# Adaptive-norm transformer block: convolution and attention mixer, then gated feed-forward

A Trainium2 kernel in Tile, and a series of changes to it. Each change is traced through the code, then its result is given.

The kernel normalizes and modulates the input, projects it into a 31-tap convolution branch and an eight-head attention branch, mixes both back, and runs a feed-forward layer by seven-product block multiplication. Each fp32 operand of `mm3` is split into a high and a low float32r part, and `mm3` adds three TensorE products per step into PSUM banks. VectorE, ScalarE and GpSimd do sums, scaling and evacuation; DMAs stage weights through the two-slot `wst` tags "raw", "whi" and "wlo", and intermediate results through DRAM tiles. The prologue follows the order in `SEQ`: while `ada_load`, `ada_sum` and `ada_turn` produce modulation columns, `h_t`, `h_scale`, `h_split` and `h_mm` use them to fill four `pg` accumulators. Tile derives every semaphore from the reads and writes, and a tile waits for a free slot of its tag at its first write.

## The inputs

The reference program's inputs, by name, type and shape:

~~~text
x: float32 [1, 1024, 1024]
c: float32 [1, 1024]
w_in: float32 [1, 1024, 2568]
b_f: float32 [1, 8]
conv_w: float32 [1, 31, 512]
conv_b: float32 [1, 512]
conv_ln_g: float32 [1, 512]
conv_ln_b: float32 [1, 512]
w_o: float32 [1, 1024, 1024]
w_ffn_in: float32 [1, 1024, 5632]
w_ffn_out: float32 [1, 2816, 1024]
mix_pre_g: float32 [1, 1024]
mix_post_g: float32 [1, 1024]
ffn_pre_g: float32 [1, 1024]
ffn_post_g: float32 [1, 1024]
ada_w: float32 [1, 1024, 6144]
ada_b: float32 [1, 6144]
~~~

## The kernel

This version passes the check below. Parts that the changes do not touch are left out, as marked.

~~~python
from contextlib import ExitStack
import concourse.bass as bass
import concourse.tile as tile
from concourse import mybir
from concourse.masks import make_identity
from concourse._compat import with_exitstack
F32 = mybir.dt.float32
F32R = mybir.dt.float32r
BF16 = mybir.dt.bfloat16
AF = mybir.ActivationFunctionType
ALU = mybir.AluOpType
PSUM = bass.MemoryType.PSUM
DRAM = bass.MemoryType.DRAM
P = 128
S = 1024
D = 1024
NK = D // P
NT = S // P
AW = 512
NH = 8
HD = 64
CK = 31
PAD = CK - 1
DFF = 2816
NF = DFF // P
# ... lines 26 to 29 left out
EPS = 1e-6
NEG = -1.0e30
SEQ = """c k X2 r X1 L0 Y2 X3 Y3 X0 L1 Y1 v L2 A0 A1 Y0 B0 T00 A2 B1 H00 T10 L3 W0 H10 A3 B2 T30 S00 T20 B3 S10 X7 W1 V0 V1 H20 H30 Y7 S30 M00 L4 S20 X6 X4 A4 M30 B4 Y6 X5 L5 T40 M10 H40 Y5 M20 Y4 T01 S40 H01 T41 M40 S01 H41 S41 A5 T11 L6 T21 L7 A6 H11 M01 T31 H21 M41 S21 B5 H31 S11 b T60 M21 S31 B6 T61 H60 M11 H61 T50 S60 H50 M31 T51 A7 M60 B7 S61 H51 S51 T70 H70 M61 S50 S70 T71 H71 M51 M50 M70 S71 M71 w"""
# ... lines 33 to 39 left out
):
# ... lines 41 to 48 left out
    def pool(name, bufs=1, side=None, space=None):
        kw = {}
        if space is not None:
            kw["space"] = space
        if side is not None:
            kw["side"] = side
        es = ExitStack()
        p = es.enter_context(tc.tile_pool(name=name, bufs=bufs, reuse_waits="tile", **kw))
        return p, es
    dram = ctx.enter_context(tc.tile_pool(name="dram", bufs=1, space=DRAM))
    mixC = dram.tile([D - AW, S], F32, name="mixC")
    mixA = dram.tile([2, AW, S], F32, name="mixA")
    ncum_d = dram.tile([NH, S], F32, name="ncum_d")
    x1_d = dram.tile([S, D], F32, name="x1_d")
    qk_d = dram.tile([4, 4, P, S], F32, name="qk_d")
    act_d = dram.tile([NF, P, S], F32, name="act_d")
    cst = ctx.enter_context(tc.tile_pool(name="cst", bufs=1))
    wst = ctx.enter_context(tc.tile_pool(name="wst", bufs=2))
    ident = cst.tile([P, P], F32, name="ident")
    make_identity(nc, ident)
    identr = cst.tile([P, P], F32R, name="identr")
    nc.vector.tensor_copy(identr, ident)
    maskr = cst.tile([P, P], F32R, name="maskr")
    onesf = cst.tile([P, P], F32, name="onesf")
    nc.vector.memset(onesf, 1.0)
    nhalf = cst.tile([P, 8], F32, name="nhalf")
    nc.vector.memset(nhalf, -0.5)
    g1b = cst.tile([P, D], F32, name="g1b")
    HF = [slice(0, 512), slice(512, 1024)]
    NV = 76
    C_MP, C_AB, C_FP, C_CB, C_LG, C_LB = 0, 8, 56, 64, 68, 72
    bfb = cst.tile([P, NH], F32, name="bfb")
    cw = cst.tile([P, 4, CK], F32, name="cw")
    vT = cst.tile([P, NV], F32, name="vT")
    ab1 = cst.tile([P, 48], F32, name="ab1")
    cact = cst.tile([P, NK], F32, name="cact")
    psT, psT_es = pool("psT", 1, space=PSUM)
    psI, psI_es = pool("psI", 1, space=PSUM)
    cvp, cvp_es = pool("cvp", 2, side="right")
    hTp, hTp_es = pool("hTp", 1, side="right")
    hTh = hTp.tile([P, NK, S], F32R, name="hTh")
    hTl = hTp.tile([P, NK, S], F32R, name="hTl")
    stp, stp_es = pool("stp", 2)
    def gbank(name):
        return psI.tile([P, 512], F32, tag="mm", name=name, bufs=5)
    def tbank(name):
        return psT.tile([P, 512], F32, tag="tr", name=name, bufs=2)
    cwr = stp.tile([CK, AW], F32, name="cwr", bufs=1)
    crow = stp.tile([NK, P], F32, name="crow", bufs=1)
    vrows = stp.tile([C_FP, P], F32, name="vrows", bufs=1)
    vrows2 = stp.tile([NV - C_FP, P], F32, name="vrows2", bufs=1)
    mask32 = stp.tile([P, P], F32, name="mask32", bufs=1)
    nc.gpsimd.memset(mask32, 0.0)
    nc.gpsimd.affine_select(
        out=mask32, in_=mask32, pattern=[[-1, P]], compare_op=ALU.is_ge,
        fill=NEG, base=0, channel_multiplier=1,
    )
    nc.gpsimd.tensor_copy(maskr, mask32)
    def c_load():
        nc.scalar.dma_start(crow, c[0].rearrange("(r q) -> r q", q=P))
        nc.scalar.activation(cact, onesf[:, :NK], AF.Silu)
    def c_act():
        pc = tbank("pc")
        nc.tensor.transpose(pc[:, :NK], crow, ident[:NK, :NK])
        nc.scalar.activation(cact, pc[:, :NK], AF.Silu)
    def rows(r0, n, src):
        d = vrows[r0 : r0 + n, :] if r0 < C_FP else vrows2[r0 - C_FP : r0 - C_FP + n, :]
        (nc.gpsimd if 0 else nc.scalar).dma_start(d, src[0].rearrange("(r q) -> r q", q=P))
    def rows_load():
        rows(C_MP, 8, mix_pre_g)
        rows(C_AB, 48, ada_b)
    def rows_turn():
        pv0 = tbank("pv0")
        nc.tensor.transpose(pv0[:, :C_FP], vrows, ident[:C_FP, :C_FP])
        nc.vector.tensor_copy(vT[:, :C_FP], pv0[:, :C_FP])
        nc.vector.tensor_scalar_add(ab1, vT[:, C_AB : C_AB + 48], 1.0)
# ... lines 125 to 132 left out
    def conv_turn():
        pv0 = tbank("pv0")
        nc.tensor.transpose(pv0[:, : NV - C_FP], vrows2, ident[: NV - C_FP, : NV - C_FP])
        nc.vector.tensor_copy(vT[:, C_FP:], pv0[:, : NV - C_FP])
        for cb in range(4):
            pt = tbank("ptc")
            nc.tensor.transpose(pt[:, :CK], cwr[:, cb * P : (cb + 1) * P], ident[:CK, :CK])
            nc.vector.tensor_copy(cw[:, cb, :], pt[:, :CK])
    xhat = stp.tile([P, NT, D], F32, name="xhat", bufs=1)
    ss = cst.tile([P, NT], F32, name="ss")
    rstd = cst.tile([P, NT], F32, name="rstd")
    def rstd_of(dst, src, n):
        nc.gpsimd.tensor_scalar(dst, src, 1.0 / n, EPS, ALU.mult, ALU.add)
        nc.gpsimd.tensor_tensor(dst, dst, nhalf[:, : dst.shape[-1]], ALU.pow)
    xts = {}
    def x_load(t):
        xt = xts[t] = stp.tile([P, D], F32, tag="xt", name="xt", bufs=3)
        nc.sync.dma_start(xt, xd[t * P : (t + 1) * P, :])
        jk = stp.tile([P, D], BF16, tag="jk", name="jk")
        nc.scalar.activation(jk, xt, AF.Square, accum_out=ss[:, t : t + 1])
        rstd_of(rstd[:, t : t + 1], ss[:, t : t + 1], D)
    def x_scale(t):
        xt = xts.pop(t)
        if str(t) in '124':
            nc.scalar.activation(xhat[:, t, :], xt, AF.Copy, scale=rstd[:, t : t + 1])
        else:
            nc.gpsimd.tensor_scalar(xhat[:, t, :], xt, rstd[:, t : t + 1], 0.0, ALU.mult, ALU.add)
    def ada_acc(w, acc):
        nc.vector.tensor_scalar_mul(acc, w[:, 0], cact[:, 0:1])
        for a in range(1, NK):
            nc.vector.scalar_tensor_tensor(acc, w[:, a], cact[:, a : a + 1], acc, ALU.mult, ALU.add)
    acol = cst.tile([P, 2, NK], F32, name="acol")
    bcol = cst.tile([P, 2, NK], F32, name="bcol")
    def ada_sc(dst, src, m, j, pre0):
        nc.vector.scalar_tensor_tensor(
            dst, src, ab1[:, m * 8 + j : m * 8 + j + 1], vT[:, pre0 + j : pre0 + j + 1], ALU.add, ALU.mult)
    def ada_sh(dst, src, m, j):
        nc.vector.tensor_tensor(dst, src, vT[:, C_AB + m * 8 + j : C_AB + m * 8 + j + 1], ALU.add)
    aw = {}
    def ada_load(j):
        w = aw[j] = stp.tile([P, NK, 2, P], F32, tag="adaw", name="adaw", bufs=3)
        for m in range(2):
            nc.sync.dma_start(w[:, :, m, :], ada_v[:, :, m * D + j * P : m * D + (j + 1) * P])
    aacc = {}
    def ada_sum(j):
        w, npe, na = aw[j], int('40100000'[j]), int('22212111'[j])
        acc = stp.tile([P, 2, 2, P], F32, tag="adac", name="adac", bufs=2)
        aacc[j] = acc, na
        for a in range(npe, NK):
            d = acc[:, (a - npe) % na]
            if a - npe < na:
                nc.vector.tensor_scalar_mul(d, w[:, a], cact[:, a : a + 1])
            else:
                nc.vector.scalar_tensor_tensor(d, w[:, a], cact[:, a : a + 1], d, ALU.mult, ALU.add)
    def ada_turn(j):
        acc, na = aacc.pop(j)
        w, npe = aw.pop(j), int('40100000'[j])
        pt = gbank("pada")
        for m in range(2):
            ops = [(w[:, a, m, :], cact[:, a : a + 1]) for a in range(npe)] + [
                (acc[:, z, m], onesf[:, 0:1]) for z in range(na)]
            for z, (st, mv) in enumerate(ops):
                nc.tensor.matmul(pt[:, m : m + 1], st, mv, start=z == 0, stop=z == len(ops) - 1)
        ada_sc(acol[:, 0, j : j + 1], pt[:, 1:2], 1, j, C_MP)
        ada_sh(bcol[:, 0, j : j + 1], pt[:, 0:1], 0, j)
    def ada_cols(pl, accs, engs):
        w = {}
        def load(i):
            if i < 2 * NK:
                m, j = 4 - i // NK, i % NK
                w[i] = pl.tile([P, NK, P], F32, tag="adaw", name="adaw2", bufs=3)
                (nc.scalar if 1 else nc.sync).dma_start(w[i], ada_v[:, :, m * D + j * P : m * D + (j + 1) * P])
# ... lines 205 to 225 left out
    def ada_cols_end(accs, pt):
        for i in range(2 * NK):
            nc.tensor.matmul(pt[:, i : i + 1], accs[i], onesf[:, 0:1], start=True, stop=True)
        ac, bc = acol[:, 1], bcol[:, 1]
        nc.vector.tensor_tensor(ac, pt[:, :NK], ab1[:, 4 * NK : 5 * NK], ALU.add)
        nc.vector.tensor_tensor(ac, ac, vT[:, C_FP : C_FP + NK], ALU.mult)
        nc.vector.tensor_tensor(bc, pt[:, NK : 2 * NK], vT[:, C_AB + 3 * NK : C_AB + 4 * NK], ALU.add)
    def ada_row(pl, m, gvec, dst, n, bank):
        for h in range(D // n):
            w = pl.tile([P, NK, n], F32, tag="adaw", name="adawr", bufs=2)
            c0 = m * D + h * n
            nc.sync.dma_start(w, ada_v[:, :, c0 : c0 + n])
            br = pl.tile([P, 2, n], F32, tag="adab", name="adab", bufs=1)
            nc.sync.dma_start(br[:, 0], ada_b[0:1, c0 : c0 + n].broadcast_to([P, n]))
            nc.sync.dma_start(br[:, 1], gvec[0:1, h * n : (h + 1) * n].broadcast_to([P, n]))
            yield
            acc = pl.tile([P, n], F32, tag="adac", name="adacr", bufs=2)
            ada_acc(w, acc)
            yield
            pt = bank("padar")
            nc.tensor.matmul(pt[:, :n], onesf, acc, start=True, stop=True)
            d = dst[:, h * n : (h + 1) * n]
            nc.vector.tensor_tensor(d, pt[:, :n], br[:, 0], ALU.add)
            nc.vector.tensor_tensor(d, d, br[:, 1], ALU.mult)
    WT = 4 * 264
    def split(raw, hi, lo, eng):
        nc.scalar.copy(hi, raw)
        eng.tensor_tensor(lo, raw, hi.bitcast(F32), ALU.subtract)
    def wload(src, a, n, eng, pl=None):
        if pl is None:
            raw = wst.tile([P, WT], F32, tag="raw", name="raw", bufs=2)
            hi = wst.tile([P, WT], F32R, tag="whi", name="whi", bufs=2)
            lo = wst.tile([P, WT], F32R, tag="wlo", name="wlo", bufs=2)
        else:
            raw, hi, lo = [
                pl.tile([P, a * n], dt, name=nm) for nm, dt in (("raw1", F32), ("whi1", F32R), ("wlo1", F32R))]
# ... lines 262 to 264 left out
        return v(hi), v(lo)
    def mm3(ps, sh, sl, mh, ml, first, last):
        nc.tensor.matmul(ps, sh, mh, start=first, stop=False)
        nc.tensor.matmul(ps, sh, ml, start=False, stop=False)
        nc.tensor.matmul(ps, sl, mh, start=False, stop=last)
    def rcopy(dst, src):
        nc.sync.dma_start(dst.bitcast(F32) if dst.dtype == F32R else dst,
                          src.bitcast(F32) if src.dtype == F32R else src)
    def wcol(col0):
        return wload(w_in_v[:, :, col0 : col0 + P], NK, P, WENG)
    def projmm(w, h):
        wh, wl = w
        pt = gbank("mm")
        for a in range(NK):
            mm3(pt, wh[:, a], wl[:, a], hTh[:, a, HF[h]], hTl[:, a, HF[h]], a == 0, a == NK - 1)
        return pt
    def pump(n):
        for _ in range(min(n, len(pool_work))):
            pool_work.pop(0)()
    ready = {}
    def ahead(key, f):
        if key not in ready:
            ready[key] = f()
# ... lines 288 to 299 left out
    def tick(us):
        due[0] += us
        while due[0] >= 1.36:
            due[0] -= 1.36
            pump(1)
    WENG = nc.gpsimd if 0 else nc.vector
    POOL_UNITS = [(int(z[0]), int(z[1])) for z in "00,01,11".split(",")]
    pool_work = []
    def conv_sig(sgs, pgate):
        sg = cvp.tile([P, 512], F32, tag="sg", name="sg", bufs=2)
        nc.scalar.activation(sg, pgate, AF.Sigmoid)
        sgs.append(sg)
    def conv_glu(u, h, pval, sg):
        nc.vector.tensor_tensor(u[:, PAD + h * 512 : PAD + (h + 1) * 512], pval, sg, ALU.mult)
    nu = [0]
    def conv_u():
        u = cvp.tile([P, PAD + S], F32, tag=f"u{nu[0]}", name="u", bufs=1)
        nu[0] += 1
        nc.vector.memset(u[:, :PAD], 0.0)
        return u
    cacc = {}
    def conv_unit(cb, h, u, eng, put):
        acc = cvp.tile([P, 512], F32, tag=f"ca{cb}{h}", name="cacc", bufs=1)
        cacc[cb, h] = acc
        ps = psI.tile([P, 512], F32, tag="cs", name="csum", bufs=1) if eng is nc.vector else None
        def tap(j):
            def f():
                w = cw[:, cb, j : j + 1]
                us = u[:, h * 512 + j : h * 512 + j + 512]
                if j == 0:
                    eng.tensor_scalar(
                        acc if ps is None else ps, us, w, vT[:, C_CB + cb : C_CB + cb + 1], ALU.mult, ALU.add)
                elif eng is nc.vector:
                    eng.scalar_tensor_tensor(ps if j < CK - 1 else acc, us, w, ps, ALU.mult, ALU.add)
                else:
                    tmp = cvp.tile([P, 512], F32, tag="ctmp", name="ctmp", bufs=2)
                    if 1:
                        nc.scalar.activation(tmp, us, AF.Copy, scale=w)
                    else:
                        eng.tensor_scalar(tmp, us, w, 0.0, ALU.mult, ALU.add)
                    eng.tensor_tensor(acc, acc, tmp, ALU.add)
            return f
        for j in range(CK):
            put(tap(j))
    def conv_taps(cb, u):
        for h in range(2):
            if (cb, h) in POOL_UNITS:
                conv_unit(cb, h, u, nc.gpsimd, pool_work.append)
            else:
                conv_unit(cb, h, u, nc.vector, later)
    def later(f, *a):
        with tc.high_priority(offset=-2000):
            f(*a)
    NG = 2
    g0, graw = {}, {}
    pg = [[gbank(f"pg{i}{h}") for h in range(2)] for i in range(NG)]
    def g_load(i):
        col0 = (CG0, CV0)[i]
        graw[i] = wst.tile([P, WT], F32, tag="raw", name="raw", bufs=2)
        nc.sync.dma_start(graw[i][:, :D].rearrange("p (a n) -> p a n", n=P), w_in_v[:, :, col0 : col0 + P])
    def g_split(i):
        raw = graw.pop(i)
        hi = wst.tile([P, WT], F32R, tag="whi", name="whi", bufs=2)
        lo = wst.tile([P, WT], F32R, tag="wlo", name="wlo", bufs=2)
        split(raw[:, :D], hi[:, :D], lo[:, :D], nc.gpsimd if str(i) in '8' else nc.vector)
        g0[i] = [t[:, :D].rearrange("p (a n) -> p a n", n=P) for t in (hi, lo)]
    tps = {}
    def h_t(a, h):
        pt = tps[a, h] = tbank("ptx")
        for t in range(4):
            nc.tensor.transpose(
                pt[:, t * P : (t + 1) * P], xhat[:, 4 * h + t, a * P : (a + 1) * P], ident)
    h32s = {}
    def h_scale(a, h):
        h32 = h32s[a, h] = stp.tile([P, 512], F32, tag="h32", name="h32", bufs=3)
        nc.scalar.activation(
            h32, tps.pop((a, h)), AF.Identity, bias=bcol[:, 0, a : a + 1], scale=acol[:, 0, a : a + 1])
    def h_split(a, h):
        split(h32s.pop((a, h)), hTh[:, a, HF[h]], hTl[:, a, HF[h]], nc.gpsimd)
    def h_mm(a, h):
        for i in range(NG):
            wh, wl = g0[i]
            mm3(pg[i][h], wh[:, a], wl[:, a], hTh[:, a, HF[h]], hTl[:, a, HF[h]], a == 0, a == NK - 1)
# ... lines 383 to 404 left out
    def vw(g, z):
        n = 256 + (0 if g else NH)
        def f():
            if z == 0:
                raw = wst.tile([P, WT], F32, tag="raw", name="raw", bufs=2)
                hi = wst.tile([P, WT], F32R, tag="whi", name="whi", bufs=2)
                lo = wst.tile([P, WT], F32R, tag="wlo", name="wlo", bufs=2)
            else:
                raw, hi, lo = [vxp.tile([P, 4 * n], dt, name=f"{nm}{g}")
                               for nm, dt in (("vraw", F32), ("vhi", F32R), ("vlo", F32R))]
            v = lambda t: t[:, : 4 * n].rearrange("p (a n) -> p a n", n=n)
            nc.sync.dma_start(v(raw)[:, :, :256], w_in_v[:, 4 * z : 4 * z + 4, V0 + g * 256 : V0 + (g + 1) * 256])
            if g == 0:
                nc.sync.dma_start(v(raw)[:, :, 256:], w_in_v[:, 4 * z : 4 * z + 4, F0 : F0 + NH])
            split(raw[:, : 4 * n], hi[:, : 4 * n], lo[:, : 4 * n], WENG)
            return v(hi), v(lo)
        return ("v", g, z), f
    def conv_tile(cb, nxt):
        sgs = []
        proj(CG0 + cb * P, lambda h, pt: conv_sig(sgs, pt), nxt=col(CV0 + cb * P))
        u = conv_u()
        proj(CV0 + cb * P, lambda h, pt: conv_glu(u, h, pt, sgs[h]), nxt=nxt)
        conv_taps(cb, u)
    vp, vp_es = pool("vp", 1)
    vv = vp.tile([P, NT, NH, 2, HD], F32R, name="vv")
# ... lines 430 to 438 left out
    ff = lsp.tile([P, NT, NH], F32, name="ff")
    zrow = lsp.tile([NH, 512], F32, name="zrow")
    nc.vector.memset(zrow, 0.0)
    def fgate():
        lt = lsp.tile([P, NT * NH], F32, name="lt")
        le = lsp.tile([P, NT * NH], F32, name="le")
        lu = lsp.tile([P, NT * NH], F32, name="lu")
        lw = lsp.tile([P, NT * NH], F32, name="lw")
# ... lines 447 to 457 left out
        ncum = lsp.tile([NH, S], F32, name="ncum")
# ... lines 459 to 498 left out
    A, B = slice(0, HD), slice(HD, P)
    ALLP = slice(0, P)
    def kq_tile(g, hd):
        z = hd % (2 if g == "q3" else 3)
        return qk_pools[2 * z if g == "q3" else z].tile([P, S], F32R, tag=f"{g}{z}", name=f"{g}_{hd}", bufs=1)
    def k_place(k2, e, th, tl, cs):
        hr = (A, B)[e]
        rcopy(k2[A, cs], (th, tl)[e][hr])
        rcopy(k2[B, cs], (tl, th)[e][hr])
    def q_place(q2, e, tq, cs):
        for dr in (A, B):
            rcopy(q2[dr, cs], tq[(A, B)[e]])
    heads = {}
    def kq(pr, after=lambda: None):
# ... lines 513 to 516 left out
        def kuse(h, pt):
            th = qkt.tile([P, 512], F32R, tag="th", name="th", bufs=1)
            tl = qkt.tile([P, 512], F32R, tag="tl", name="tl", bufs=1)
# ... lines 520 to 528 left out
        def quse(h, pt):
            tq = qkt.tile([P, 512], F32R, tag="tq", name="tq", bufs=1)
            nc.scalar.activation(tq, pt, AF.Copy, scale=0.125)
            ql = qkt.tile([P, 512], F32R, tag="tql", name="tql", bufs=1)
# ... lines 533 to 552 left out
    def conv_norm(t):
# ... lines 554 to 557 left out
        bs = lnp.tile([P, 6], F32, tag="bs", name="bs")
        nc.vector.bn_stats(bs, pt)
        mv = lnp.tile([P, 4], F32, tag="mv", name="mv")
# ... lines 561 to 563 left out
        xn = lnp.tile([P, 512], F32, tag="xn", name="xn", bufs=3)
        nc.vector.tensor_scalar(xn, pt, mv[:, 0:1], mv[:, 3:4], ALU.subtract, ALU.mult)
        return t, xn
    def conv_silu(t, xn):
        pm = tbank("ptm")
        m32 = lnp.tile([P, 4, P], F32, tag="m32", name="m32")
# ... lines 570 to 582 left out
    ASCH = [int(z) for z in "211222222200"]
    def ada_step2():
        n = ASCH.pop(0)
        for _ in range(n):
            next(ada2, None)
    def early_step():
        if not accs:
            pump(1000)
            for tag in ("sg", "sg", "ctmp", "ctmp"):
                t = cvp.tile([P, 512], F32, tag=tag, name="aacc", bufs=2)
                accs.extend(t[:, z * P : (z + 1) * P] for z in range(4))
        ada_step2()
# ... lines 595 to 599 left out
    LS = 2
    nt = [0]
    def nck_load(nck, hd, eng):
        eng.dma_start(nck, ncum_d[hd : hd + 1, :].broadcast_to([P, S]))
    def norm_step():
# ... lines 605 to 619 left out
    def nck0_tile():
        nck0.append(wst.tile([P, WT], F32, tag="raw", name="raw", bufs=2)[:, :S])
        return nck0[0]
# ... lines 623 to 631 left out
    if 1:
        warm = cst.tile([P, 1], F32, name="warm")
# ... lines 634 to 645 left out
    woh = wop.tile([P, NK, D], F32R, name="woh")
    wol = wop.tile([P, NK, D], F32R, name="wol")
    atp, atp_es = pool("atp", 2)
    NZ = 2
    zt = [[atp.tile([P, 512], F32R, name=f"z{g}{n}", bufs=1) for g in "hl"] for n in range(NZ)]
# ... lines 651 to 653 left out
    ones_n = cst.tile([P, 1], F32, name="ones_n")
    nc.gpsimd.memset(ones_n, -1.0)
    nks = {}
    RP = 1
    class Unit:
        def __init__(self, hd, j):
            self.hd, self.j = hd, j
            self.pms = []
            self.post = []
        def chunks(self):
# ... lines 664 to 666 left out
            for i in (2 * j, 2 * j + 1):
                W = (i + 1) * P
                qs = slice(i * P, (i + 1) * P)
                pm = atp.tile([P, 256 * (j + 1)], F32, tag=f"pm{j}", name="pm", bufs=int("2233"[j]))
                nm = atp.tile([P, 4], F32, tag="nm", name="nm", bufs=16)
                self.pms.append(pm)
                nch = (W + 511) // 512
                for z in range(nch):
# ... lines 675 to 679 left out
                    sp = psA.tile([P, 512], F32, tag="sp", name="sp", bufs=4)
# ... lines 681 to 687 left out
                    def red(sp=sp, pm=pm, nm=nm, c0=c0, wr=wr, z=z):
                        nc.vector.tensor_tensor_reduce(
                            out=pm[:, c0 : c0 + wr], in0=sp[:, :wr], in1=nck[:, c0 : c0 + wr],
                            scale=-1.0, scalar=(3.0e38 if z == 0 else nm[:, 0:1]),
                            op0=ALU.add, op1=ALU.min, accum_out=nm[:, z : z + 1])
                    def exp(pm=pm, nm=nm, W=W, nch=nch):
                        nc.scalar.activation(
                            pm[:, :W], pm[:, :W], AF.Exp, bias=nm[:, nch - 1 : nch], scale=-1.0,
                            accum_out=nm[:, 2:3])
                    def norm(pm=pm, nm=nm, W=W):
                        if RP:
                            nc.gpsimd.tensor_tensor(nm[:, 3:4], nm[:, 2:3], ones_n, ALU.pow)
                        else:
                            nc.vector.reciprocal(nm[:, 3:4], nm[:, 2:3])
                        nc.gpsimd.tensor_scalar(pm[:, :W], pm[:, :W], nm[:, 3:4], 0.0, ALU.mult, ALU.add)
                    yield mms, red, (exp if last else None), (norm if last else None)
        def groups(self):
            hd, j = self.hd, self.j
            self.pv = psA.tile([P, 512], F32, tag="pv", name="pv", bufs=2)
            for g in range(j + 1):
                yield Group(self, 2 * g)
        def out(self):
            hd, j, pv = self.hd, self.j, self.pv
            ao = atp.tile([P, 256], F32, tag="ao", name="ao", bufs=2)
            nc.scalar.copy(ao, pv[:, :256])
            def add():
                for z in range(2):
                    nc.sync.dma_start(
                        mixA[z, hd * HD : (hd + 1) * HD, j * 256 : (j + 1) * 256], ao[z * HD : (z + 1) * HD, :])
            return add
    nz = [0]
    class Group:
        def __init__(self, u, b0):
            self.u, self.b0 = u, b0
            self.diag = b0 == 2 * u.j
        def transposes(self):
# ... lines 724 to 734 left out
            else:
                self.hl = [atp.tile([P, 512], F32R, tag=g, name=g, bufs=4) for g in ("ph", "pl")]
            self.cols = slice(P if self.diag else 0, 512)
        def high(self):
            nc.scalar.copy(self.hl[0][:, self.cols], self.pt[:, self.cols])
        def low(self):
            cs = self.cols
            nc.vector.tensor_tensor(
                self.hl[1][:, cs], self.pt[:, cs], self.hl[0][:, cs].bitcast(F32), ALU.subtract)
# ... lines 744 to 759 left out
    def w_o_work():
        tags = "raw,whi,wlo".split(",")
        raws = []
        def load(i):
            if i < NK:
                n, c = divmod(i, NK // 2)
                raws.append(wst.tile([P, WT], F32, tag=tags[i % len(tags)], name="raw", bufs=2)[:, :D].rearrange("p (a n) -> p a n", n=512))
                (nc.sync, nc.scalar, nc.gpsimd)[2].dma_start(raws[i], w_o_v[:, 2 * c : 2 * c + 2, HF[n]])
# ... lines 768 to 775 left out
    def head_load(hd):
# ... lines 777 to 785 left out
        else:
            nks[hd] = atp.tile([P, S], F32, tag="nck", name="nck", bufs=2)
            nck_load(nks[hd], hd, nc.sync)
    def all_chunks():
        head_load(0)
        for u in units:
            if u.j == 0:
                head_load(u.hd + 1)
            yield from u.chunks()
    def all_groups():
        for u in units:
            yield from u.groups()
    HB = 8
# ... lines 799 to 805 left out
    PO, LP = 0, 2
    def pv_step():
        if len(pend) >= LP or (pend and g is None):
            p = pend.pop(0)
            p.products()
            if p.end:
                defer.append(p.u.out())
    NGR = 80
# ... lines 814 to 870 left out
    g2b = g2p.tile([P, D], F32, name="g2b")
    h2p, h2p_es = pool("h2p", 1)
    bop = {}
    def b_tiles(pl, ids):
        for i in ids:
            bop[i] = [pl.tile([P, 4, 512], F32R, name=f"b{i}{z}") for z in "hl"]
    b_tiles(h2p, (2, 4))
    bfp, bfp_es = pool("bfp", 1)
    bf = [[bfp.tile([P, 4, 512], F32, name=f"bf{k}{h}") for h in range(2)] for k in range(2)]
    b1 = bfp.tile([P, 4, 512], F32, name="b1")
    (b11, b12), (b21, b22) = bf
    def b_split(i, src):
        for a in range(4):
            split(src[:, a], bop[i][0][:, a], bop[i][1][:, a], nc.vector)
    def h2_t(xt, t):
        hh, cs = t // 4, slice(t % 4 * P, (t % 4 + 1) * P)
        for z in range(2):
# ... lines 888 to 891 left out
            for c in range(4):
                a = 4 * z + c
                dst, src = bf[z][hh][:, c, cs], pt[:, c * P : (c + 1) * P]
                sc, sh = acol[:, 1, a : a + 1], bcol[:, 1, a : a + 1]
                if t >= 7 and c % 2:
                    nc.vector.tensor_scalar(dst, src, sc, sh, ALU.mult, ALU.add)
                else:
                    nc.scalar.activation(dst, src, AF.Identity, bias=sh, scale=sc)
    def h2_sums(t):
        cs = slice(t % 4 * P, (t % 4 + 1) * P)
        e = nc.vector if str(t) in "67" else nc.gpsimd
        e.tensor_tensor(b1[:, :, cs], b11[:, :, cs], b22[:, :, cs], ALU.add)
        e.tensor_tensor(b21[:, :, cs], b21[:, :, cs], b22[:, :, cs], ALU.add)
        e = nc.vector if str(t) in "6" else nc.gpsimd
        e.tensor_tensor(b11[:, :, cs], b11[:, :, cs], b12[:, :, cs], ALU.add)
        e.tensor_tensor(b12[:, :, cs], b12[:, :, cs], b22[:, :, cs], ALU.subtract)
    yp, yp_es = pool("yp", 2)
    def fw_load(f):
        raws = []
        for c0 in (f * P, DFF + f * P):
            raw = wst.tile([P, WT], F32, tag="raw", name="raw", bufs=2)
            nc.sync.dma_start(raw[:, :D].rearrange("p (a n) -> p a n", n=P), w1_v[:, :, c0 : c0 + P])
            raws.append(raw)
        g, u = raws
        return {"11": g[:, :512], "12": g[:, 512:1024], "21": u[:, :512], "22": u[:, 512:1024]}
    AOPS = {1: ("11", ALU.add, "22"), 2: ("21", ALU.add, "22"), 3: ("11",), 4: ("22",),
            5: ("11", ALU.add, "12"), 6: ("21", ALU.subtract, "11"), 7: ("12", ALU.subtract, "22")}
    GROUPS = ((2, 4), (5, 1), (7, 3), (6,))
    fwp = {}
    def fw_tile(kind, ids):
        return fwp["l" if ids[0] == 2 else "r"].tile([P, 512 * len(ids)], F32R, name=f"fw{kind}{ids[0]}")
    def fw_operands(blk, ids):
        hi, lo = fw_tile("h", ids), fw_tile("l", ids)
        sm = None
        if any(len(AOPS[i]) == 3 for i in ids):
            sm = fwp["s"].tile([P, 1024], F32, tag="sm", name="sm", bufs=fwp["n"])
        srcs = []
        for z, i in enumerate(ids):
            o = AOPS[i]
            if len(o) == 3:
                d = sm[:, z * 512 : (z + 1) * 512]
                nc.gpsimd.tensor_tensor(d, blk[o[0]], blk[o[2]], o[1])
                srcs.append(d)
            else:
                srcs.append(blk[o[0]])
        if len(ids) == 2 and all(len(AOPS[i]) == 3 for i in ids):
            split(sm, hi, lo, nc.vector)
        else:
            for z in range(len(ids)):
                zs = slice(z * 512, (z + 1) * 512)
                split(srcs[z], hi[:, zs], lo[:, zs], nc.vector)
        return {i: (hi[:, z * 512 : (z + 1) * 512], lo[:, z * 512 : (z + 1) * 512]) for z, i in enumerate(ids)}
    def fw_all(f):
        blk = fw_load(f)
        ws = {}
        for ids in GROUPS[1 if f < NE else 0 :]:
            ws.update(fw_operands(blk, ids))
        return ws
    fw0, fw0_es = pool("fw0", 1)
    fwp.update(s=fw0, n=1)
    def early(f):
        u = fw0.tile([P, 1024], F32, tag="sm", name="u_e", bufs=1)
        hi, lo = [fw0.tile([P, 1024], F32R, name=f"e{z}{f}") for z in "hl"]
        nc.sync.dma_start(
            u.rearrange("p (a n) -> p a n", n=P), w1_v[:, :, DFF + f * P : DFF + (f + 1) * P])
        for z in (1, 0):
            zs = slice(z * 512, (z + 1) * 512)
            if z == 0:
                nc.gpsimd.tensor_tensor(u[:, zs], u[:, zs], u[:, 512:], ALU.add)
            split(u[:, zs], hi[:, zs], lo[:, zs], nc.vector)
        return {i: (hi[:, zs], lo[:, zs]) for i, zs in ((2, slice(0, 512)), (4, slice(512, 1024)))}
    def product(i, w):
        pt = psB.tile([P, 512], F32, tag="mm", name="mm", bufs=6)
        for a in range(4):
            cs = slice(a * P, (a + 1) * P)
            mm3(pt, w[0][:, cs], w[1][:, cs], bop[i][0][:, a], bop[i][1][:, a], a == 0, a == 3)
        return pt
    NE = 2
    first = []
    mixA_v = mixA.rearrange("z (a p) s -> z p a s", p=P)
    ss2 = cst.tile([P, NT, 4], F32, name="ss2")
    ss3 = cst.tile([P, 2], F32, name="ss3")
    def h2_tile(t, xt):
        h2_t(xt, t)
        if t == 3:
            with tc.high_priority(offset=-100):
                b_split(2, b11)
                for a in range(4):
                    nc.gpsimd.tensor_tensor(b1[:, a], b21[:, a], b11[:, a], ALU.subtract)
                b_split(4, b1)
        elif t > 3:
            h2_sums(t)
    def mix_load(t):
        ts_ = slice(t * P, (t + 1) * P)
        raw = wst.tile([P, WT], F32, tag="raw", name="raw", bufs=2)
        hi = wst.tile([P, WT], F32R, tag="whi", name="whi", bufs=2)
        lo = wst.tile([P, WT], F32R, tag="wlo", name="wlo", bufs=2)
        v = lambda t: t[:, :D].rearrange("p (a n) -> p a n", n=P)
        ml = wst.tile([P, WT], F32, tag="raw", name="raw", bufs=2)[:, :512].rearrange("p (a n) -> p a n", n=P)
        nc.sync.dma_start(ml, mixA_v[1, :, :, ts_])
        nc.sync.dma_start(v(raw)[:, :4], mixA_v[0, :, :, ts_])
        nc.sync.dma_start(v(raw)[:, 4:], mixC_v[:, :, ts_])
        (nc.vector if t in [int(z) for z in "0"] else nc.gpsimd).tensor_tensor(v(raw)[:, :4], v(raw)[:, :4], ml, ALU.add)
        split(raw[:, :D], hi[:, :D], lo[:, :D], WENG)
        return v(hi), v(lo)
    ew = []
    mx = {}
    done = []
    for t in range(NT):
        if t == 6:
            with tc.high_priority(offset=-100):
                ew.extend(early(f) for f in range(NE))
        mh, ml = mx.pop(t) if t in mx else mix_load(t)
        if 1 and t + 1 < NT:
            mx[t + 1] = mix_load(t + 1)
        xt = yp.tile([P, D], F32, tag="xt2", name="xt2", bufs=4)
        nc.sync.dma_start(xt, xd[t * P : (t + 1) * P, :])
        yt = yp.tile([P, D], F32, tag="yt", name="yt", bufs=2)
        pys = [psB.tile([P, 512], F32, tag="mm", name="py", bufs=6) for n in range(2)]
        for n in range(2):
            py = pys[n]
            for a in range(NK):
                if t == 0 and n == 1:
                    next(wo, None)
                mm3(py, mh[:, a], ml[:, a], woh[:, a, HF[n]], wol[:, a, HF[n]], a == 0, a == NK - 1)
            nc.scalar.activation(yt[:, HF[n]], py, AF.Square, accum_out=ss2[:, t, n : n + 1])
        nc.vector.tensor_tensor(ss2[:, t, 2:3], ss2[:, t, 0:1], ss2[:, t, 1:2], ALU.add)
        rstd_of(ss2[:, t, 3:4], ss2[:, t, 2:3], D)
        for n in range(2):
            nc.vector.scalar_tensor_tensor(
                yt[:, HF[n]], pys[n], ss2[:, t, 3:4], g1b[:, HF[n]], ALU.mult, ALU.mult)
        nc.vector.tensor_tensor(yt, yt, xt, ALU.add)
        nc.sync.dma_start(x1_d[t * P : (t + 1) * P, :], yt)
        nc.scalar.activation(xt, yt, AF.Square, accum_out=ss[:, t : t + 1])
        rstd_of(rstd[:, t : t + 1], ss[:, t : t + 1], D)
        (nc.vector if t == 7 else nc.gpsimd).tensor_scalar(xt, yt, rstd[:, t : t + 1], 0.0, ALU.mult, ALU.add)
        done.append((t, xt))
        if len(done) > 1:
            h2_tile(*done.pop(0))
    wop_es.close()
    h2q, h2q_es = pool("h2q", 1, side="right")
    b_tiles(h2q, (7, 1, 5))
    fwr, fwr_es = pool("fwr", 1, side="right")
    fwp["r"] = fwr
    for f in range(NE):
        ps = []
        for i in (2, 4):
            ps.append(product(i, ew[f][i]))
            if (f, i) == ((0, 2), (0, 4), (1, 2), (1, 4))[2]:
                h2_tile(*done.pop(0))
        first.append(ps)
    blk = fw_load(0)
    ws = {}
    with tc.high_priority(offset=-60):
        for ids in GROUPS[1:3]:
            ws.update(fw_operands(blk, ids))
    for i, src in ((5, b22), (1, b1), (7, b21)):
        b_split(i, src)
        if i == 1:
            ws.update(fw_operands(blk, GROUPS[3]))
    fw0_es.close()
    yp_es.close()
    h2r, h2r_es = pool("h2r", 1, side="right")
    b_tiles(h2r, (6, 3))
    fwe, fwe_es = pool("fwe", 1, side="right")
    add, sub = ALU.add, ALU.subtract
    tt = nc.vector.tensor_tensor
    def sums24(f, m, m4):
        m2, u0, p = [fwe.tile([P, 512], F32, tag=g, name=g, bufs=2) for g in ("m2", "u0", "p")]
        nc.scalar.copy(m2, m)
        tt(u0, m4, m2, add)
        if f < NE:
            nc.scalar.copy(p, m4)
            m4 = p
        return m2, u0, p, m4
    firsts = [sums24(f, *first[f]) for f in range(NE)]
    for i, src in ((3, b12), (6, b11)):
        b_split(i, src)
    bfp_es.close()
    fw, fw_es = pool("fw", 1)
    def ft(name, bufs=1):
        return fw.tile([P, 512], F32, tag=name, name=name, bufs=bufs)
    row2 = ada_row(fw, 5, ffn_post_g, g2b, 128, tbank)
    fwp.update(l=fw, s=fw, n=2)
    for _ in range(2):
        fw.tile([P, 1024], F32, tag="sm", name="sm", bufs=2)
    for g in ("g0", "g1", "y"):
        ft(g)
    def out_operands(k):
        d, w = [wst.tile([P, WT], F32, tag="raw", name="raw", bufs=2) for _ in range(2)]
        hi = wst.tile([P, WT], F32R, tag="whi", name="whi", bufs=2)
        lo = wst.tile([P, WT], F32R, tag="wlo", name="wlo", bufs=2)
        nc.sync.dma_start(d[:, :512], act_d[k, :, HF[0]])
        for z in range(2):
            nc.sync.dma_start(w[:, z * 512 : (z + 1) * 512], w2_v[:, z * (NF // 2) + k, HF[1]])
# ... lines 1087 to 1137 left out
    for b in ("a22", "b22"):
        for k in reversed(range(NH2)):
            otiles[b, k] = ob.tile([P, 512], F32, name=f"{b}{k}")
    def a_load(b, k):
# ... lines 1142 to 1144 left out
        else:
            t = op.tile([P, 512], F32, tag=f"a11{k}" if b == "11" else f"ax{k}", name="ablk", bufs=1)
        nc.sync.dma_start(t, act_d[z * NH2 + k, :, HF[r]])
        blocks["a" + b, k] = t
    def w2_load(b, k):
# ... lines 1150 to 1152 left out
        elif b == "11":
            t = op.tile([P, 512], F32, tag=f"b11{k}", name="bblk", bufs=1)
        else:
            t = op.tile([P, 512], F32, tag="bs", name="bblk", bufs=4)
        nc.sync.dma_start(t, w2_v[:, z * NH2 + k, HF[n]])
        blocks["b" + b, k] = t
    PRODS = (
# ... lines 1160 to 1168 left out
    def loads(i):
        if i < len(seq):
            pr, k = seq[i]
            for b in pr[3]:
                (a_load if b[0] == "a" else w2_load)(b[1:], k)
    def operand_sums(pr, k):
        _, ao, bo, _ = pr
        sm = None
        if len(ao) == 3 or len(bo) == 3:
            if pr[0] == 6 and k >= NH2 - 4:
                sm = op.tile([P, 512], F32, tag="bs", name="sm6", bufs=4)
            else:
                sm = wst.tile([P, WT], F32, tag="raw", name="raw", bufs=2)
# ... lines 1182 to 1199 left out
    def w2_sum(k):
        t = op.tile([P, 512], F32, name=f"bsum{k}", bufs=1)
        tt(t, blocks["b11", k], blocks["b12", k], add)
        blocks["bsum", k] = t
    def opmm(ps, t, hi, lo, first, last):
        ts_ = slice(t * P, (t + 1) * P)
        mm3(ps, hi[:, ts_], lo[:, ts_], hi[:, 512:1024], lo[:, 512:1024], first, last)
    def ctile(n, t):
        return op.tile([P, 512], F32, tag=f"c{n}{t}", name="c", bufs=1)
    def x1_load(t, pl, tag, bufs):
        x1 = pl.tile([P, D], F32, tag=tag, name="x1", bufs=bufs)
        nc.sync.dma_start(x1, x1_d[t * P : (t + 1) * P, :])
        return x1
    def sumsq(t, n, src):
        jk = op.tile([P, 512], BF16, tag="jk4", name="jk4", bufs=2)
        nc.scalar.activation(jk, src, AF.Square, accum_out=ss2[:, t, n : n + 1])
    def scaled(c, n, eng):
        eng.tensor_tensor(c, c, g2b[:, HF[n]], ALU.mult)
    def rms(t):
        nc.vector.tensor_tensor(ss2[:, t, 2:3], ss2[:, t, 0:1], ss2[:, t, 1:2], ALU.add)
        rstd_of(ss2[:, t, 3:4], ss2[:, t, 2:3], D)
    def finish(t, ys, x1):
        for n in range(2):
            nc.vector.scalar_tensor_tensor(
                ys[n], ys[n], ss2[:, t, 3:4], x1[:, HF[n]], ALU.mult, ALU.add)
            nc.sync.dma_start(outd[t * P : (t + 1) * P, HF[n]], ys[n])
    pend = []
    def evac(i, t, m):
        def q(f, *a, at=0):
            pend.append((at, lambda: f(*a)))
        def new(c, copy=True):
            C[c, t] = ctile(c, t)
            if copy:
                nc.scalar.copy(C[c, t], m)
        def acc(c, op=add):
            if op == add:
                tt(C[c, t], m, C[c, t], add)
            else:
                tt(C[c, t], C[c, t], m, sub)
# ... lines 1239 to 1250 left out
            def c1():
                acc(11, sub)
                sumsq(t, 0, C[11, t])
            def c2():
                acc(12)
                sumsq(t, 1, C[12, t])
            def c3():
                rms(t)
                for n in range(2):
                    scaled(C[11 + n, t], n, nc.gpsimd if n <= 0 else nc.vector)
            x1 = x1_load(t, op, "x1", 2) if t < 2 else None
            def c4():
                finish(t, (C[11, t], C[12, t]), x1 or x1_load(t, op, "x1", 2))
# ... lines 1264 to 1268 left out
            def c1():
                acc(21)
                sumsq(4 + t, 0, C[21, t])
# ... lines 1272 to 1274 left out
    PF = 4
    C = {}
    KL = 6
    n = len(seq)
    sums, ops, late = {}, {}, []
    def prep_sums(j):
        if j < n:
            sums[j] = operand_sums(*seq[j])
    def prep_split(j):
# ... lines 1284 to 1291 left out
        if pr[0] == 6 and k >= NH2 - KL + 2:
            hi, lo = [ol.tile([P, 1024], F32R, tag=f"{g}{k}", name=g, bufs=1) for g in ("hi", "lo")]
        else:
            hi = wst.tile([P, WT], F32R, tag="whi", name="whi", bufs=2)
            lo = wst.tile([P, WT], F32R, tag="wlo", name="wlo", bufs=2)
# ... lines 1297 to 1314 left out
    for j, (pr, k) in enumerate(seq):
        i = pr[0]
        if k == 0:
            m = [psC.tile([P, 512], F32, tag="o", name=f"m{t}", bufs=8) for t in range(4)]
# ... lines 1319 to 1336 left out
    def finish_part(t, n):
        ys = (C[21, t], y2[t])[n]
        nc.vector.scalar_tensor_tensor(
            ys, ys, ss2[:, 4 + t, 3:4], x1s[t][:, HF[n]], ALU.mult, ALU.add)
        nc.sync.dma_start(outd[(4 + t) * P : (5 + t) * P, HF[n]], ys)
    for t in range(3):
# ... lines 1343 to 1346 left out
        y2.append(op.tile([P, 512], F32, tag="bs", name="y2", bufs=4))
# ... lines 1348 to 1354 left out
    y2.append(op.tile([P, 512], F32, tag="bs", name="y2", bufs=4))
    c22, ts_, rs = C[22, 3], slice(3 * P, 4 * P), ss2[:, 7]
    jk = op.tile([P, 512], BF16, tag="jk4", name="jk4", bufs=2)
    banks = m[3], psC.tile([P, 512], F32, tag="o", name="mq", bufs=8)
# ... lines 1359 to 1381 left out
_INS = ["x", "c", "w_in", "b_f", "conv_w", "conv_b", "conv_ln_g", "conv_ln_b", "w_o",
        "w_ffn_in", "w_ffn_out", "mix_pre_g", "mix_post_g", "ffn_pre_g", "ffn_post_g",
        "ada_w", "ada_b"]
_OUTS = [((1, 1024, 1024), "float32")]
def kernel(**inputs):
# ... lines 1387 to 1393 left out
    for name in _INS:
        a = _np.ascontiguousarray(inputs[name])
        arrays[f"in_{name}_dram"] = a
        args.append(nc.dram_tensor(f"in_{name}_dram", a.shape, _mybir.dt.from_np(a.dtype), kind="ExternalInput").ap())
    for i, (shape, dtype) in enumerate(_OUTS):
        dt = _mybir.dt.from_np(_np.dtype(dtype))
        args.append(nc.dram_tensor(f"out_{i}_dram", shape, dt, kind="ExternalOutput").ap())
# ... lines 1401 to 1406 left out
~~~

## The check

Each version is built for the chip and then run in the instruction-level simulator with its race detector on. The run must end, and the outputs must be finite and agree with the reference within bounds. A version can fail by a data race (a PSUM bank conflict among them), a semaphore race, a deadlock, NaN or inf, wrong values, a read of memory that it has not written, or a refusal by the build. The simulator fills memory that was never written with NaN and refuses most reads of bytes that still belong to an earlier tile. Tile gives a tile its slot at its first write; tiles of one tag take their slots in the order in which the code first writes them, while other ready work may be reordered; a deadlock over slots is found when the kernel is built.

## Change 1, to the kernel above

~~~diff
--- before.py
+++ after.py
@@ -90,7 +90,7 @@
     hTl = hTp.tile([P, NK, S], F32R, name="hTl")
     stp, stp_es = pool("stp", 2)
     def gbank(name):
-        return psI.tile([P, 512], F32, tag="mm", name=name, bufs=5)
+        return psI.tile([P, 512], F32, tag="mm", name=name, bufs=4)
     def tbank(name):
         return psT.tile([P, 512], F32, tag="tr", name=name, bufs=2)
     cwr = stp.tile([CK, AW], F32, name="cwr", bufs=1)
~~~

The change lowers the slot count of the "mm" PSUM tag behind `gbank` from five to four. Two things are to be checked: whether every `pada` tile of `ada_turn` can get an "mm" slot while the four `pg` accumulators of `h_mm` are open, and whether the later `projmm` tiles can rotate through four slots with each released before its slot is next needed.

`SEQ` prints the prologue's order. Its one-digit steps `L`, `A`, `B` follow the data order of `ada_load`, `ada_sum`, `ada_turn`; its two-digit steps `T`, `H`, `S`, `M` follow that of `h_t`, `h_scale`, `h_split`, `h_mm`. `B0` to `B3` stand before `M00`, and each `pada` is free once `ada_sc` and `ada_sh` have read it. `M00` first writes `pg[0][0]` and `pg[1][0]`, `B4` borrows a third slot, and `M01` first writes `pg[0][1]` and `pg[1][1]`. Four of four slots are then held, and the `pada` of `B5` is next.

No `pg` slot can come free for it. `M50` and `M51` still have to accumulate into these banks. They read `hTh[:, 5]`, which `h_split` makes from the output of `h_scale`; `h_scale` reads column 5 of `acol`, which `ada_sc` in `B5` takes from that same `pada`. The circle is closed.

A `projmm` tile is filled and then read by a consumer such as `conv_sig`, so these tiles need no fifth slot of their own. They read every `hTh[:, a]`, so they queue behind the stuck `pada`, and the build ends in a deadlock.

Verdict: it deadlocks.

Result: the version deadlocked.

~~~text
DeadlockException: Deadlock detected!
Tile pada_455 (needed by I-456, InstMatmult from kernel.py::195) is waiting for a slot of tag 'mm' of pool 'psI' (bufs=4); all of that tag's slots are held by pg00_119, pg01_120, pg10_121, pg11_122.
Tile raw_747 (needed by I-750, InstDMACopy from kernel.py::262) is waiting for a slot of tag 'raw' (without tag= or offset=, a tile's tag is its name) of pool 'wst' (bufs=2); all of that tag's slots are held by raw_635, raw_666.
Tile whi_636 (needed by I-639, InstTensorCopy from kernel.py::252) is waiting for a slot of tag 'whi' (without tag= or offset=, a tile's tag is its name) of pool 'wst' (bufs=2); all of that tag's slots are held by whi_281, whi_285.
If the tiles on a line above must be live at the same time, raise bufs= for their tag or give some of them another tag.
[cut]
~~~

## Change 2, to the kernel above

~~~diff
--- before.py
+++ after.py
@@ -79,6 +79,8 @@
     C_MP, C_AB, C_FP, C_CB, C_LG, C_LB = 0, 8, 56, 64, 68, 72
     bfb = cst.tile([P, NH], F32, name="bfb")
     cw = cst.tile([P, 4, CK], F32, name="cw")
+    cwn = cst.tile([P, 4, CK // 2], F32, name="cwn")
+    cbn = cst.tile([P, 4], F32, name="cbn")
     vT = cst.tile([P, NV], F32, name="vT")
     ab1 = cst.tile([P, 48], F32, name="ab1")
     cact = cst.tile([P, NK], F32, name="cact")
@@ -90,14 +92,14 @@
     hTl = hTp.tile([P, NK, S], F32R, name="hTl")
     stp, stp_es = pool("stp", 2)
     def gbank(name):
-        return psI.tile([P, 512], F32, tag="mm", name=name, bufs=5)
+        return psI.tile([P, 512], F32, tag="mm", name=name, bufs=4)
     def tbank(name):
         return psT.tile([P, 512], F32, tag="tr", name=name, bufs=2)
     cwr = stp.tile([CK, AW], F32, name="cwr", bufs=1)
     crow = stp.tile([NK, P], F32, name="crow", bufs=1)
     vrows = stp.tile([C_FP, P], F32, name="vrows", bufs=1)
     vrows2 = stp.tile([NV - C_FP, P], F32, name="vrows2", bufs=1)
-    mask32 = stp.tile([P, P], F32, name="mask32", bufs=1)
+    mask32 = g1b[:, :P]
     nc.gpsimd.memset(mask32, 0.0)
     nc.gpsimd.affine_select(
         out=mask32, in_=mask32, pattern=[[-1, P]], compare_op=ALU.is_ge,
@@ -138,6 +140,9 @@
             pt = tbank("ptc")
             nc.tensor.transpose(pt[:, :CK], cwr[:, cb * P : (cb + 1) * P], ident[:CK, :CK])
             nc.vector.tensor_copy(cw[:, cb, :], pt[:, :CK])
+        nc.vector.scalar_tensor_tensor(
+            cwn, cw[:, :, 0 : CK - 1 : 2], -1.0, cw[:, :, 1::2], ALU.mult, ALU.subtract)
+        nc.vector.tensor_scalar(cbn, vT[:, C_CB : C_CB + 4], -2.0, 0.0, ALU.mult, ALU.add)
     xhat = stp.tile([P, NT, D], F32, name="xhat", bufs=1)
     ss = cst.tile([P, NT], F32, name="ss")
     rstd = cst.tile([P, NT], F32, name="rstd")
@@ -148,7 +153,7 @@
     def x_load(t):
         xt = xts[t] = stp.tile([P, D], F32, tag="xt", name="xt", bufs=3)
         nc.sync.dma_start(xt, xd[t * P : (t + 1) * P, :])
-        jk = stp.tile([P, D], BF16, tag="jk", name="jk")
+        jk = stp.tile([P, D], BF16, tag="jk", name="jk", bufs=1)
         nc.scalar.activation(jk, xt, AF.Square, accum_out=ss[:, t : t + 1])
         rstd_of(rstd[:, t : t + 1], ss[:, t : t + 1], D)
     def x_scale(t):
@@ -157,10 +162,12 @@
             nc.scalar.activation(xhat[:, t, :], xt, AF.Copy, scale=rstd[:, t : t + 1])
         else:
             nc.gpsimd.tensor_scalar(xhat[:, t, :], xt, rstd[:, t : t + 1], 0.0, ALU.mult, ALU.add)
-    def ada_acc(w, acc):
-        nc.vector.tensor_scalar_mul(acc, w[:, 0], cact[:, 0:1])
+    def ada_acc(w, acc, run=None):
+        run = acc if run is None else run
+        nc.vector.tensor_scalar_mul(run, w[:, 0], cact[:, 0:1])
         for a in range(1, NK):
-            nc.vector.scalar_tensor_tensor(acc, w[:, a], cact[:, a : a + 1], acc, ALU.mult, ALU.add)
+            nc.vector.scalar_tensor_tensor(
+                run if a < NK - 1 else acc, w[:, a], cact[:, a : a + 1], run, ALU.mult, ALU.add)
     acol = cst.tile([P, 2, NK], F32, name="acol")
     bcol = cst.tile([P, 2, NK], F32, name="bcol")
     def ada_sc(dst, src, m, j, pre0):
@@ -187,7 +194,7 @@
     def ada_turn(j):
         acc, na = aacc.pop(j)
         w, npe = aw.pop(j), int('40100000'[j])
-        pt = gbank("pada")
+        pt = psI.tile([P, 512], F32, tag="cs", name="pada", bufs=2)
         for m in range(2):
             ops = [(w[:, a, m, :], cact[:, a : a + 1]) for a in range(npe)] + [
                 (acc[:, z, m], onesf[:, 0:1]) for z in range(na)]
@@ -240,7 +247,7 @@
             nc.sync.dma_start(br[:, 1], gvec[0:1, h * n : (h + 1) * n].broadcast_to([P, n]))
             yield
             acc = pl.tile([P, n], F32, tag="adac", name="adacr", bufs=2)
-            ada_acc(w, acc)
+            ada_acc(w, acc, bank("adar")[:, :n])
             yield
             pt = bank("padar")
             nc.tensor.matmul(pt[:, :n], onesf, acc, start=True, stop=True)
@@ -321,7 +328,7 @@
     def conv_unit(cb, h, u, eng, put):
         acc = cvp.tile([P, 512], F32, tag=f"ca{cb}{h}", name="cacc", bufs=1)
         cacc[cb, h] = acc
-        ps = psI.tile([P, 512], F32, tag="cs", name="csum", bufs=1) if eng is nc.vector else None
+        ps = psI.tile([P, 512], F32, tag="cs", name="csum", bufs=2) if eng is nc.vector else None
         def tap(j):
             def f():
                 w = cw[:, cb, j : j + 1]
@@ -341,7 +348,37 @@
             return f
         for j in range(CK):
             put(tap(j))
+    def conv_pair(cb, u):
+        acc = cvp.tile([P, S], F32, tag=f"cq{cb}", name="cacc", bufs=1)
+        for h in range(2):
+            cacc[cb, h] = acc[:, HF[h]]
+        N, M = S // 2, CK // 2
+        pa, pb = [psI.tile([P, 512], F32, tag="cs", name="csum", bufs=2) for _ in range(2)]
+        sm = cvp.tile([P, N + M - 1], F32, tag="csm", name="csm", bufs=1)
+        bias = vT[:, C_CB + cb : C_CB + cb + 1]
+        w = lambda j: cw[:, cb, j : j + 1]
+        at = lambda j, n=N: u[:, j : j + 2 * n - 1 : 2]
+        v = nc.vector
+        later(v.tensor_scalar, pa, at(0), w(0), bias, ALU.mult, ALU.add)
+        for j in range(2, CK, 2):
+            later(v.scalar_tensor_tensor, pa, at(j), w(j), pa, ALU.mult, ALU.add)
+        later(v.tensor_scalar, pb, at(1), w(1), 0.0, ALU.mult, ALU.add)
+        for j in range(3, CK, 2):
+            later(v.scalar_tensor_tensor, pb if j < CK - 2 else acc[:, 0::2], at(j), w(j), pb, ALU.mult, ALU.add)
+        later(v.tensor_tensor, sm, at(1, N + M - 1), at(2, N + M - 1), ALU.add)
+        pb = pb[:, : N - 1]
+        later(v.scalar_tensor_tensor, pb, pa[:, 1:], cbn[:, cb : cb + 1], acc[:, 0 : S - 2 : 2], ALU.add, ALU.add)
+        later(v.tensor_tensor, acc[:, 0::2], pa, acc[:, 0::2], ALU.add)
+        for i in range(M):
+            later(v.scalar_tensor_tensor, pb, sm[:, i : i + N - 1], cwn[:, cb, i : i + 1], pb, ALU.mult, ALU.add)
+        later(v.scalar_tensor_tensor, acc[:, 1 : S - 1 : 2], sm[:, M : M + N - 1], w(CK - 1), pb, ALU.mult, ALU.subtract)
+        jk = cvp.tile([P, CK], F32, tag="cjk", name="cjk", bufs=1)
+        later(lambda: v.tensor_tensor_reduce(
+            out=jk, in0=u[:, S - 1 : S - 1 + CK], in1=cw[:, cb, :], scale=1.0, scalar=bias,
+            op0=ALU.mult, op1=ALU.add, accum_out=acc[:, S - 1 : S]))
     def conv_taps(cb, u):
+        if cb >= 2:
+            return conv_pair(cb, u)
         for h in range(2):
             if (cb, h) in POOL_UNITS:
                 conv_unit(cb, h, u, nc.gpsimd, pool_work.append)
~~~

The change computes conv blocks 2 and 3 by the paired-output `conv_pair`, regroups PSUM slots between "mm" and "cs", runs `ada_acc` through PSUM, and trims SBUF tiles. Two things are to be checked: whether `conv_pair` writes every element of `acc` with the full 31-tap sum and one bias, and whether `pada`, `csum`, `pa` and `pb` can share two "cs" slots without a wait cycle.

With `N = 512` and `M = 15`, `pa[n]` gets the bias and the 16 even taps of output 2n. Step `j = 29` leaves the 15 odd taps in `acc[:, 0::2]`, and adding `pa` completes the 512 even outputs. Before that, `pb` takes the even taps of 2n+2, the odd taps of 2n and, through `cbn`, minus one bias. The `cwn` steps subtract (w[2i]+w[2i+1])·(u[2n+2i+1]+u[2n+2i+2]). Subtracting `pb` from `sm` times `w(CK - 1)` cancels every shifted term, w[30]·u[2n+32] included, leaving 31 taps and one bias for odd outputs 1 to 1021. `tensor_tensor_reduce` writes output 1023 from `u`'s last 31 columns.

All "cs" tiles use `bufs=2`, and 4 + 2 + 2 banks make eight. The eight `pada` come first, because `u` of the later blocks needs all of `hTh`; `ada_sc` and `ada_sh` release each. `POOL_UNITS` leaves one `csum`, for (1, 0), followed by `pa`, `pb` of blocks 2 and 3. No holder's chain needs a later "cs" tile beyond its own pair, so each slot returns. The four `pg` fill "mm" with no `pada` behind them.

Verdict: it passes the check.

Result: the version passed the check.

## Change 3, on top of change 2

~~~diff
--- before.py
+++ after.py
@@ -184,13 +184,16 @@
     def ada_sum(j):
         w, npe, na = aw[j], int('40100000'[j]), int('22212111'[j])
         acc = stp.tile([P, 2, 2, P], F32, tag="adac", name="adac", bufs=2)
+        run = psI.tile([P, 512], F32, tag="cs", name="arun", bufs=2).rearrange("p (z m n) -> p z m n", z=2, m=2)
         aacc[j] = acc, na
         for a in range(npe, NK):
-            d = acc[:, (a - npe) % na]
+            z = (a - npe) % na
+            d = run[:, z]
             if a - npe < na:
                 nc.vector.tensor_scalar_mul(d, w[:, a], cact[:, a : a + 1])
             else:
-                nc.vector.scalar_tensor_tensor(d, w[:, a], cact[:, a : a + 1], d, ALU.mult, ALU.add)
+                nc.vector.scalar_tensor_tensor(
+                    d if a + na < NK else acc[:, z], w[:, a], cact[:, a : a + 1], d, ALU.mult, ALU.add)
     def ada_turn(j):
         acc, na = aacc.pop(j)
         w, npe = aw.pop(j), int('40100000'[j])
@@ -247,7 +250,7 @@
             nc.sync.dma_start(br[:, 1], gvec[0:1, h * n : (h + 1) * n].broadcast_to([P, n]))
             yield
             acc = pl.tile([P, n], F32, tag="adac", name="adacr", bufs=2)
-            ada_acc(w, acc, bank("adar")[:, :n])
+            ada_acc(w, acc)
             yield
             pt = bank("padar")
             nc.tensor.matmul(pt[:, :n], onesf, acc, start=True, stop=True)
~~~

The change runs the `ada_sum` chains in a PSUM tile `arun` of tag "cs" and returns `ada_row` to accumulating in SBUF. Two things are to be checked: whether `arun` and `pada` tiles, in the order of their first writes, always find one of the two "cs" slots released, and whether the last step of each chain alone writes the `acc[:, z]` that `ada_turn` reads.

In `SEQ` the `ada_sum` steps `A` and `ada_turn` steps `B` run A0 A1 B0 A2 B1 A3 B2 B3 A4 B4 A5 A6 B5 B6 A7 B7, which is the order of first writes of `arun` and `pada`. An `arun` ends when its chains land in `acc`. That needs `w`, loaded earlier in `SEQ`, and one of two "adac" slots, so `ada_turn(j - 2)` must have read its `acc`; B(j-2) stands before A(j) for every j from 2 to 7. A `pada` ends after `ada_sc` and `ada_sh`, and its `acc` comes from an earlier A. Every "cs" holder therefore waits only on steps ahead of it, and a slot always comes back, also at A5 A6.

A step writes `acc[:, z]` when `a + na` reaches 8: `a = 7` for one chain, `a = 6` and `a = 7` for two. With `j = 2` the chains are 1, 3, 5, 7 and 2, 4, 6, so step 6 ends the second. The shortest, at `j = 0`, are 4, 6 and 5, 7, so no chain ends at `tensor_scalar_mul`. Each `acc[:, z]` with `z` below `na` gets one complete write, and `ada_turn` reads exactly `range(na)`.

Verdict: it passes the check.

Result: the version passed the check.

## Change 4, to the kernel above

~~~diff
--- before.py
+++ after.py
@@ -90,14 +90,14 @@
     hTl = hTp.tile([P, NK, S], F32R, name="hTl")
     stp, stp_es = pool("stp", 2)
     def gbank(name):
-        return psI.tile([P, 512], F32, tag="mm", name=name, bufs=5)
+        return psI.tile([P, 512], F32, tag="mm", name=name, bufs=4)
     def tbank(name):
         return psT.tile([P, 512], F32, tag="tr", name=name, bufs=2)
     cwr = stp.tile([CK, AW], F32, name="cwr", bufs=1)
     crow = stp.tile([NK, P], F32, name="crow", bufs=1)
     vrows = stp.tile([C_FP, P], F32, name="vrows", bufs=1)
     vrows2 = stp.tile([NV - C_FP, P], F32, name="vrows2", bufs=1)
-    mask32 = stp.tile([P, P], F32, name="mask32", bufs=1)
+    mask32 = g1b[:, :P]
     nc.gpsimd.memset(mask32, 0.0)
     nc.gpsimd.affine_select(
         out=mask32, in_=mask32, pattern=[[-1, P]], compare_op=ALU.is_ge,
~~~

The change lowers the "mm" tag behind `gbank` from five slots to four and builds `mask32` inside `g1b` instead of its own tile. Two things are to be checked: whether each `pada` tile of `ada_turn` can get an "mm" slot while the four `pg` accumulators are open, and whether `maskr` is copied from `mask32` before anything else writes those columns of `g1b`.

`ada_turn` takes `pt = gbank("pada")`, and `h_mm` writes the four `pg` tiles of the same "mm" tag. `SEQ` orders them, with `B` for `ada_turn` and `M` for `h_mm`, each after the steps that feed it. `B0` to `B3` precede `M00`; `M00` opens `pg[0][0]` and `pg[1][0]`; `B4` uses a third slot and frees it after `ada_sh`; `M01` opens `pg[0][1]` and `pg[1][1]`. All four slots are held when `B5` comes to its first matmul.

The `pada` of `B5` then waits for a `pg` bank. Each `pg` bank still lacks its product of `a = 5`, from `M50` or `M51`. That product reads `hTh[:, 5]`, written by `h_split` from `h_scale`, which reads column 5 of `acol` and `bcol`. Those columns are written in `B5` from `pada` itself, so neither side can move.

The mask is in order. `memset`, `affine_select` and the `tensor_copy` into `maskr` are consecutive `nc.gpsimd` lines, no line between the making of `g1b` and them writes it, and Tile's dependency tracking holds any later write of those columns behind the copy's read. The build still stops on the "mm" deadlock.

Verdict: it deadlocks.

Result: the version deadlocked.

~~~text
DeadlockException: Deadlock detected!
Tile pada_454 (needed by I-455, InstMatmult from kernel.py::195) is waiting for a slot of tag 'mm' of pool 'psI' (bufs=4); all of that tag's slots are held by pg00_118, pg01_119, pg10_120, pg11_121.
Tile raw_746 (needed by I-749, InstDMACopy from kernel.py::262) is waiting for a slot of tag 'raw' (without tag= or offset=, a tile's tag is its name) of pool 'wst' (bufs=2); all of that tag's slots are held by raw_634, raw_665.
Tile whi_635 (needed by I-638, InstTensorCopy from kernel.py::252) is waiting for a slot of tag 'whi' (without tag= or offset=, a tile's tag is its name) of pool 'wst' (bufs=2); all of that tag's slots are held by whi_280, whi_284.
If the tiles on a line above must be live at the same time, raise bufs= for their tag or give some of them another tag.
[cut]
~~~
